# A change to a kernel

A Trainium2 kernel in raw Bass. Each change is traced through the code before it is run; then its result is given, and at the end why.

## The inputs

From the reference program:

~~~python
D_MODEL = 1024
BATCH = 1
SEQ = 256
DEPTH = 2
DEC_BATCH = 1
DEC_SEQ = 2048
PAST_LEN = 128
GRID_W = 64
HEAD_DIM = 64
EPS = 1e-6
NEG = -1e30
NA_HEADS = 8
NA_WIN_H = 8
NA_WIN_W = 16
WB_HEADS = 8
WB_KV_HEADS = 2
WB_WINDOW = 128
WB_BLOCK = 128
T5_BUCKETS = 32
T5_MAX_DIST = 128
MLA_HEADS = 16
MLA_Q_RANK = 256
MLA_KV_RANK = 128
MLA_NOPE = 64
MLA_ROPE = 32
MLA_V = 64
ROPE_THETA = 10000.0
MLA_QBLOCK = 128
NA_W = NA_HEADS * HEAD_DIM
WB_QW = WB_HEADS * HEAD_DIM
WB_KVW = WB_KV_HEADS * HEAD_DIM
EVEN_MIX = NA_W + WB_QW
EVEN_IN = 3 * NA_W + WB_QW + 2 * WB_KVW + EVEN_MIX
ODD_MIX = MLA_HEADS * MLA_V
ODD_IN = MLA_Q_RANK + MLA_KV_RANK + MLA_ROPE + ODD_MIX
N_EVEN = (DEPTH + 1) // 2
N_ODD = DEPTH // 2
kernel_name = "hybrid_natten_swa_mla_encoder"
_drawn_inputs = setup_inputs
def setup_inputs(seed: int = 0) -> dict:
    key = jax.random.key(seed)
    ks = jax.random.split(key, 21)
    D = D_MODEL
    def nrm(k, shape, s):
        return jax.random.normal(k, shape, jnp.float32) * s
    return {
        "x_prompt": nrm(ks[0], (BATCH, SEQ, D), 1.0),
        "x_sample": nrm(ks[1], (DEC_BATCH, DEC_SEQ, D), 1.0),
        "c_prompt": nrm(ks[2], (BATCH, D), 1.0),
        "c_sample": nrm(ks[3], (DEC_BATCH, D), 1.0),
        "ada_w": nrm(ks[4], (DEPTH, D, 3 * D), 0.5 * D ** -0.5),
        "ada_b": nrm(ks[5], (DEPTH, 3 * D), 0.02),
        "norm_g": 1.0 + nrm(ks[6], (DEPTH, D), 0.02),
        "t5_bias": nrm(ks[7], (T5_BUCKETS, WB_HEADS), 0.1),
        "ev_w_in": nrm(ks[8], (N_EVEN, D, EVEN_IN), D ** -0.5),
        "na_rpb": nrm(ks[9], (N_EVEN, NA_HEADS, 2 * NA_WIN_H - 1, 2 * NA_WIN_W - 1), 0.1),
        "wb_sink": nrm(ks[10], (N_EVEN, WB_HEADS), 0.5),
        "ev_w_out": nrm(ks[11], (N_EVEN, EVEN_MIX, D), EVEN_MIX ** -0.5),
        "mla_w_in": nrm(ks[12], (N_ODD, D, ODD_IN), D ** -0.5),
        "mla_q_norm": 1.0 + nrm(ks[13], (N_ODD, MLA_Q_RANK), 0.02),
        "mla_w_qb": nrm(ks[14], (N_ODD, MLA_Q_RANK, MLA_HEADS * (MLA_NOPE + MLA_ROPE)), MLA_Q_RANK ** -0.5),
        "mla_kv_norm": 1.0 + nrm(ks[15], (N_ODD, MLA_KV_RANK), 0.02),
        "mla_w_kvb": nrm(ks[16], (N_ODD, MLA_KV_RANK, MLA_HEADS * (MLA_NOPE + MLA_V)), MLA_KV_RANK ** -0.5),
        "mla_w_out": nrm(ks[17], (N_ODD, ODD_MIX, D), ODD_MIX ** -0.5),
        "final_g": 1.0 + nrm(ks[18], (D,), 0.02),
    }
def setup_inputs(seed=0):
    import zlib
    import numpy as np
    out = dict(_drawn_inputs(seed))
    spreads = {}
    factors = {'ada_b': 6.11,
     'norm_g': 8.0,
     't5_bias': 8.0,
     'na_rpb': 8.0,
     'wb_sink': 8.0,
     'mla_q_norm': 8.0,
     'mla_kv_norm': 8.0,
     'final_g': 2.9}
    for name, (base, spread) in spreads.items():
        noise = np.random.default_rng([zlib.crc32(name.encode()), seed]).standard_normal(out[name].shape)
        drawn = base * np.exp(spread * noise) if base else spread * noise
        out[name] = __import__('jax').numpy.asarray(drawn.astype(out[name].dtype))
    for name, factor in factors.items():
        out[name] = (out[name] * factor).astype(out[name].dtype)
    return out
~~~

## The kernel

This version passes the check below. Parts that the changes do not touch are left out, as marked.

~~~python
from collections import namedtuple
from contextlib import ExitStack
import numpy as np
import concourse.bass as bass
from concourse import mybir
FP32 = mybir.dt.float32
FP32R = mybir.dt.float32r
ALU = mybir.AluOpType
ACT = mybir.ActivationFunctionType
AX = mybir.AxisListType
P = 128
D = 1024
KT = D // P
SEQ_S, SEQ_P = 2048, 256
TOK = SEQ_S + SEQ_P
# ... lines 16 to 22 left out
HD = 64
GRID_W = 64
NA_R, NA_C = 15, 31
WIN_H, WIN_W = 8, 16
SKEW = 128
SKEW_LEFT = 32
WB_PITCH = 640
WB_LEFT = 128
RELS = 511
PAIRS = 8
BAND = 4 * GRID_W
NB_S = SEQ_S // BAND
NB = TOK // BAND
QC, KC = 16, 32
KEY_COL = (0, 8, 24, 32)
COL_TABLE = (0, 1, 1, 2)
OFFSETS = 12
# ... lines 40 to 43 left out
NKT = NT_S
# ... lines 45 to 56 left out
    for i, cb in enumerate((0, 1, 3)):
# ... lines 58 to 92 left out
def local_units():
# ... lines 94 to 97 left out
    for pair in range(PAIRS):
        for at in range(NB):
            for slot in range(4):
                if pair < PAIRS // 2:
                    window, (lo, hi), shift = False, band_keys[at], 0
                else:
                    _, lo, nk, shift = tile_keys[2 * at + slot // 2]
                    window, hi = True, lo + nk
# ... lines 106 to 109 left out
def dram_ap(base, offset, pattern):
    return bass.AP(tensor=base.tensor, offset=offset, ap=pattern)
PIECES = 6
EARLY = 4
class Modulation:
    def __init__(self, nc, a, m, ctx):
        sb = lambda n, s: ctx.enter_context(nc.sbuf_tensor(f"mod_{n}", s, FP32))
# ... lines 117 to 127 left out
    def keep_columns(self, n, src):
        l, piece = divmod(n, PIECES)
        at = slice(4 * (piece % 2), 4 * (piece % 2) + 4)
        src = src[:, 0:8].rearrange("p (f b) -> p f b", b=2)
# ... lines 132 to 134 left out
class LateModulation:
    NS = [n for n in range(2 * PIECES) if n >= EARLY]
    def __init__(self, mod):
        self.mod, self.nc, self.m = mod, mod.nc, mod.m
    def allocate(self, ctx):
        nc = self.nc
        sb = lambda n, s: ctx.enter_context(nc.sbuf_tensor(f"late_{n}", s, FP32))
        sem = lambda n: ctx.enter_context(nc.semaphore(f"late_{n}"))
# ... lines 143 to 147 left out
        self.bias_in, self.skewed = sem("bias_in"), sem("skewed")
# ... lines 149 to 154 left out
    def tables(self, act, n, k):
        a, m = self.mod.a, self.m
        if n == 1:
            act.dma_start(dram_ap(m.na_skew, k * P * 960, [[960, P], [1, 960]]), a["zero_rows"]).then_inc(self.skewed, 16)
        if (n, k) == (5, 0):
            act.wait_ge(self.skewed, 128)
            act.dma_start(dram_ap(m.na_skew, SKEW_LEFT - WIN_W + 1, [[GRID_W * SKEW, 8 * NA_R], [SKEW + 1, GRID_W], [1, NA_C]]),
                          dram_ap(a["na_rpb"], 0, [[NA_C, 8 * NA_R], [0, GRID_W], [1, NA_C]])).then_inc(self.skewed, 16)
        if (n, k) == (9, 0):
            act.dma_start(dram_ap(m.wb_skew, 1, [[P * WB_PITCH, 8], [WB_PITCH + 1, P], [1, RELS]]),
                          dram_ap(m.t5_dram, 0, [[RELS, 8], [0, P], [1, RELS]])).then_inc(self.skewed, 16)
    def load_quarter(self, sp, quarter):
# ... lines 167 to 169 left out
        sp.dma_start(self.w[:, x % 2], self.mod.a["ada_w"][self.NS[i]][:, 2 * x:2 * x + 2]).then_inc(self.w_in[x % 2], 16)
    def load(self, sp, n):
# ... lines 172 to 175 left out
        if part == 0:
            if i >= 1:
                sp.wait_ge(self.spread, 2 * i)
            sp.dma_start(self.rows[:], self.mod.bias_of(self.NS[i])).then_inc(self.bias_in, 16)
# ... lines 180 to 183 left out
    def weigh(self, dve, n, k):
        nc, (i, part) = self.nc, self.turn(n)
        if part in (0, 1):
# ... lines 187 to 195 left out
            else:
                dve.wait_ge(self.weighed, done - 1)
                nc.vector.scalar_tensor_tensor(acc, w, c, acc, ALU.mult, ALU.add).then_inc(self.weighed, 1)
        if part == 2 and k == self.GATHER + 1:
            dve.wait_ge(self.bias_in, 16 * (i + 1))
            dve.wait_ge(self.gathered, i + 1)
            nc.vector.tensor_tensor(self.rows[:], self.ps[0:2], self.rows[:], ALU.add).then_inc(self.biased, 1)
        if part == 2 and self.NS[i] % PIECES < 4 and k == self.KEEP:
            dve.wait_ge(self.spread, 2 * i + 2)
            self.mod.keep_columns(self.NS[i], self.ps).then_inc(self.kept, 2)
    def gather(self, pe, n, k):
# ... lines 207 to 217 left out
        if k == self.SPREAD:
            pe.wait_ge(self.biased, i + 1)
            if columns:
                self.mod.spread_columns(self.ps, self.rows).then_inc(self.spread, 2)
            else:
                nc.tensor.matmul(self.ps[:], self.mod.pick[:, 0], self.rows[:], start=True, stop=True).then_inc(self.spread, 1)
        if k == self.SPREAD2 and not columns:
            pe.wait_ge(self.kept, 2 * i + 1)
            nc.tensor.matmul(self.ps[:], self.mod.pick[:, 1], self.rows[:], start=True, stop=True).then_inc(self.spread, 1)
# ... lines 227 to 236 left out
def start_stage(nc, a, m, mod, first_w):
    RING = 2
# ... lines 239 to 241 left out
    with ExitStack() as ctx:
        sb = lambda n, s: ctx.enter_context(nc.sbuf_tensor(f"st_{n}", s, FP32))
        sem = lambda n: ctx.enter_context(nc.semaphore(f"st_{n}"))
# ... lines 245 to 262 left out
        row_done, row_read, spread_done, piece_done = sem("row"), sem("row_read"), sem("spread"), sem("piece")
# ... lines 264 to 271 left out
        def _(sp):
# ... lines 273 to 280 left out
            for dst, src in smalls:
                sp.dma_start(dst[:], src).then_inc(small_in, 16)
# ... lines 283 to 295 left out
        def _(act):
# ... lines 297 to 315 left out
            nc.scalar.activation(mod.silu_c[:], c_cols[:], ACT.Silu).then_inc(silu_done, 1)
# ... lines 317 to 323 left out
        def _(pe):
            def spread(n):
# ... lines 326 to 328 left out
                mod.spread_columns(spread_ps, rows[:, n % 2]).then_inc(spread_done, 1)
# ... lines 330 to 351 left out
        def _(dve):
# ... lines 353 to 357 left out
            def keep(n):
                dve.wait_ge(spread_done, n + 1)
                mod.keep_columns(n, spread_ps).then_inc(piece_done, 1)
# ... lines 361 to 376 left out
            nc.vector.memset(mod.unit[:], 0.0).then_inc(const_done, 1)
# ... lines 378 to 396 left out
def project_stage(nc, a, m, name, passes, late=None, first_w=None):
    RING = 3
# ... lines 399 to 401 left out
    ITEMS = []
# ... lines 403 to 409 left out
    item_of = {it: i for i, it in enumerate(ITEMS)}
# ... lines 411 to 415 left out
    before = [sum(tiles[:n]) for n in range(len(RUNS) + 1)]
# ... lines 417 to 419 left out
    with ExitStack() as ctx:
        sb = lambda n, s, d=FP32: ctx.enter_context(nc.sbuf_tensor(f"{name}_{n}", s, d))
        sem = lambda n: ctx.enter_context(nc.semaphore(f"{name}_{n}"))
# ... lines 423 to 426 left out
        ps = [ctx.enter_context(nc.psum_tensor(f"{name}_ps{i}", [P, CH], FP32)) for i in range(BANKS)]
        raw_in = m.first_w_in if first_w else sem("raw_in")
        hi_done, lo_done, step_done, result_done = sem("hi"), sem("lo"), sem("step"), sem("result")
        if late:
            late.allocate(ctx)
        stored = [sem(f"stored{i}") for i in range(2)]
        block = ctx.enter_context(nc.Block())
        def parts(i):
# ... lines 435 to 439 left out
            slot = (n * KT + k) % RING
            return m.hT[:, k, c0:c0 + w], x_hi[:, slot, 0:w], x_lo[:, slot, 0:w]
        @block.sync
        def _(sp):
            def weights(p):
                if p >= 1:
                    sp.wait_ge(lo_done, item_of["w", p - 1, KT - 1] + 1)
                sp.dma_start(w_raw[:, :, 0:cols_of[p]], passes[p][0]).then_inc(raw_in, 16)
# ... lines 448 to 450 left out
            for n, (p, c) in enumerate(RUNS):
                if late:
                    late.load(sp, n)
                for f in range(tiles[n]):
                    sp.wait_ge(result_done, evacuated[before[n] + f])
                    dst = passes[p][4](f, c)
                    src = result[:, f, 0:width(n, f)]
                    if len(dst.shape) == 3:
                        src = src.rearrange("p (j d) -> p j d", d=dst.shape[-1])
# ... lines 460 to 469 stand in the diff
                for k in range(KT):
                    if late:
                        late.gather(pe, n, k)
                    pe.wait_ge(lo_done, item_of["x", n, k] + 1)
                    _, x_h, x_l = parts(item_of["x", n, k])
                    for f in range(tiles[n]):
                        e = before[n] + f
# ... lines 477 to 482 left out
                        else:
                            cut = slice((f - turned[n]) * P, (f - turned[n] + 1) * P)
                            w_h, w_l = w_h[:, passes[p][1]:cols_of[p]], w_l[:, passes[p][1]:cols_of[p]]
                            terms = ((x_h[:, cut], w_h), (x_h[:, cut], w_l), (x_l[:, cut], w_h))
                        for i, (lhsT, rhs) in enumerate(terms):
# ... lines 488 to 491 left out
        def _(act):
            def evacuate(n):
                _, _, func, scale, _, banded = passes[RUNS[n][0]]
                act.wait_ge(step_done, KT * (n + 1))
                if n >= 1:
                    act.wait_ge(stored[(n - 1) % 2], stores[n - 1])
# ... lines 498 to 506 left out
            for i, (kind, n, k) in enumerate(ITEMS):
                if kind == "w":
                    act.wait_ge(raw_in, 16 * (n + 1))
                elif n * KT + k >= RING:
# ... lines 511 to 515 left out
                if late and kind == "x":
                    late.keep_gate(act, n, k)
                    late.tables(act, n, k)
            evacuate(len(RUNS) - 1)
        @block.vector
        def _(dve):
            for i in range(len(ITEMS)):
                src, hi, lo = parts(i)
                dve.wait_ge(hi_done, i + 1)
                nc.vector.tensor_tensor(lo, src, hi.bitcast(FP32), ALU.subtract).then_inc(lo_done, 1)
                if late and ITEMS[i][0] == "x":
                    late.weigh(dve, *ITEMS[i][1:])
def layer0_passes(a, m):
    columns = lambda dst: lambda f, c: dst[f, :, CHUNKS[c][0]:CHUNKS[c][0] + CHUNKS[c][1]]
    w = a["ev_w"]
    passes = []
    for i, (dst, func, scale) in enumerate(((m.na_q, ACT.Copy, -HD ** -0.5), (m.na_k, ACT.Copy, 1.0), (m.na_g, ACT.Silu, 1.0),
                                            (m.wb_q, ACT.Copy, -HD ** -0.5), (m.wb_g, ACT.Silu, 1.0))):
        passes.append((w[i], 4 * P, func, scale, columns(dst), i == 0))
    passes.append((w[5], 0, ACT.Copy, 1.0, lambda f, c: m.na_v[:, (4 * c + f) * P:(4 * c + f + 1) * P].rearrange("j p d -> p j d"), False))
    key = columns(m.wb_k.rearrange("g d (o t) -> o (g d) t", o=1))
    value = lambda f, c: m.wb_v[:, :, 4 * c + f].rearrange("j p d -> p j d")
    passes.append((a["wb_w_kv"], P, ACT.Copy, 1.0, lambda f, c: key(0, c) if f == 0 else value(f - 1, c), False))
    return passes
# ... lines 540 to 545 stand in the diff
    U = len(UNITS)
    NL = 2
    TL = 4
    SB = 4
    KEY0 = 8
    W = KEY0 + 3 * P
    groups_of = [[u.group for u in UNITS if u.pair == pair] for pair in range(PAIRS)]
    mixed_to = [2 * (g + 1) for g in range(UNITS[-1].group + 1)]
    first_of = {}
    for i, u in enumerate(UNITS):
        first_of.setdefault(u.pair, i)
    with ExitStack() as ctx:
        sb = lambda n, s: ctx.enter_context(nc.sbuf_tensor(f"lc_{n}", s, FP32))
        sem = lambda n: ctx.enter_context(nc.semaphore(f"lc_{n}"))
# ... lines 560 to 573 stand in the diff
        sink = [sb(f"sink{i}", [P, 1]) for i in range(PB)]
        biased, probs, probsT = sb("biased", [P, 3, W]), sb("probs", [P, TL + 1, W]), sb("probsT", [P, 2, 3 * P])
        negpeak, total, rtotal = sb("negpeak", [P, U]), sb("total", [P, U]), sb("rtotal", [P, U])
# ... lines 577 to 583 stand in the diff
        probsT_done, pv_done, mixed_done = sem("probsT"), sem("pv"), sem("mixed")
# ... lines 585 to 595 stand in the diff
                pp, kv = pair % PB, (pair - 4) // 2
                if pair >= PB:
                    sp.wait_ge(mixed_done, mixed_to[groups_of[pair - PB][-1]])
                src = m.na_q[pair] if pair < 4 else m.wb_q[pair - 4]
                for h in range(2):
                    rows = slice(h * HD, (h + 1) * HD)
# ... lines 602 to 615 stand in the diff
                        sp.dma_start(kT[pp][rows], m.wb_k[kv]).then_inc(qk_in[pp], 16)
                        for e in range(2):
                            off = (((pair - 4) * 2 + h) * P + e * HD) * WB_PITCH + WB_LEFT
                            sp.dma_start(raw_w[pp][rows, e], dram_ap(m.wb_skew, off, [[WB_PITCH, HD], [1, 3 * P]]))\
# ... lines 620 to 636 stand in the diff
            for pair in range(PB):
                load(pair)
            for pair in range(PAIRS):
                groups_ = sorted(set(groups_of[pair]))
                cuts = [0, NB] if pair < PAIRS - 1 else [0, NB - 2, NB]
                for lo, hi in zip(cuts, cuts[1:]):
                    sp.wait_ge(mixed_done, mixed_to[groups_[hi - 1]])
                    sp.dma_start(m.mixT[pair, :, lo * BAND:hi * BAND], mixed[pair % PB][:, lo * BAND:hi * BAND])\
                      .then_inc(stored[pair % PB], 16)
                if pair + PB < PAIRS:
                    load(pair + PB)
            for pp in range(PB):
                sp.wait_ge(stored[pp], so_far(STORES, PAIRS - PB + pp))
# ... lines 650 to 663 stand in the diff
                        if made:
                            pool.wait_ge(table_done, made)
                        nc.gpsimd.tensor_tensor(table[pp], mask[:], raw[pp][:], ALU.subtract).then_inc(table_done, 1)
                        made += 1
                else:
                    for e in range(2):
                        for table, c in ((full, 0), (head, P)):
                            pool.wait_ge(table_done, made)
                            nc.gpsimd.tensor_tensor(table[pp][:, e, KEY0:W - c], mask_window[:, e, c:3 * P], raw_w[pp][:, e, c:3 * P],
                                                    ALU.subtract).then_inc(table_done, 1)
                            pool.wait_ge(table_done, made + 1)
                            nc.gpsimd.tensor_tensor(table[pp][:, e, KEY0 - 1:KEY0], zero[:], sink[pp][:], ALU.subtract)\
                              .then_inc(table_done, 1)
                            made += 2
        @block.tensor
        def _(pe):
            def score(i):
                u = UNITS[i]
                pp, n = u.pair % PB, u.nk * P
# ... lines 683 to 689 stand in the diff
                    pe.wait_ge(biased_done, i - SB + 1)
                dst = score_ps[i % SB][:, KEY0:KEY0 + n]
                lhsT = q[pp][:, 4 * u.at + u.slot].rearrange("p h x -> p (h x)")
                if u.window:
                    rhs = kT[pp][:, u.k0 * P:u.k0 * P + n]
                else:
                    rhs = kT[pp][:, u.k0 * BAND:(u.k0 + u.nk) * BAND].rearrange("p (r c) -> p r c", c=GRID_W)\
                        [:, :, KEY_COL[u.slot]:KEY_COL[u.slot] + KC]
                nc.tensor.matmul(dst, lhsT, rhs, start=True, stop=True).then_inc(scores_done, 1)
            def transpose(i):
                u = UNITS[i]
# ... lines 701 to 703 left out
                for j in range(u.nk):
# ... lines 705 to 707 left out
            def weigh(i):
                u = UNITS[i]
                pp = u.pair % PB
                if i == first_of[u.pair]:
                    pe.wait_ge(vg_in[pp], so_far(VG, u.pair))
                if u.slot == 0 and u.group >= 2:
                    pe.wait_ge(mixed_done, mixed_to[u.group - 2])
                pe.wait_ge(probsT_done, i + 1)
                for j in range(u.nk):
                    lhsT = v_w[pp][:, u.k0 + j] if u.window else v[pp][:, u.slot, u.k0 + j]
                    last = nc.tensor.matmul(out_ps[u.group % 2][:, u.slot * P:(u.slot + 1) * P], lhsT, probsT[:, i % 2, j * P:(j + 1) * P],
                                            start=(j == 0), stop=(j == u.nk - 1))
                last.then_inc(pv_done, 1)
            for i in range(U + TL + 1):
                if i < U:
                    score(i)
                if 0 <= i - TL < U:
                    transpose(i - TL)
                if 0 <= i - TL - 1 < U:
# ... lines 727 to 732 stand in the diff
                    n = UNITS[t].nk * P
                    act.wait_ge(transposed, t + 1)
                    if t >= 2:
                        act.wait_ge(pv_done, t - 1)
                    nc.scalar.activation(probsT[:, t % 2, 0:n], probsT_ps[t % 2][:, 0:n], ACT.Copy).then_inc(probsT_done, 1)
                if i < U:
                    cols = slice(KEY0 - UNITS[i].window, KEY0 + UNITS[i].nk * P)
                    act.wait_ge(biased_done, i + 1)
                    if i > TL:
                        act.wait_ge(transposed, i - TL)
                    nc.scalar.activation(probs[:, i % (TL + 1), cols], biased[:, i % 3, cols], ACT.Exp,
                                         bias=negpeak[:, i:i + 1], scale=-1.0, accum_out=total[:, i:i + 1]).then_inc(exp_done, 1)
        @block.vector
        def _(dve):
            def bias(i):
# ... lines 748 to 753 stand in the diff
                    table = (head if u.shift else full)[pp][:, u.slot % 2, cols]
                else:
                    at = 4 if u.at in (0, NB_S) else 0
                    table = (inner if u.nk == 3 else edge)[pp][:, COL_TABLE[u.slot], at:at + 4 * u.nk]\
                        .rearrange("p o c -> p (o c)")
                into, scores = biased[:, i % 3, cols], score_ps[i % SB][:, cols]
                dve.wait_ge(scores_done, i + 1)
# ... lines 761 to 767 left out
            def normalise(i):
                at = probs[:, i % (TL + 1), KEY0:KEY0 + UNITS[i].nk * P]
                dve.wait_ge(recip_done, i + 1)
                nc.vector.tensor_scalar(at, at, rtotal[:, i:i + 1], None, ALU.mult).then_inc(probs_done, 1)
            def mix(i):
                u = UNITS[i]
                pp, src = u.pair % PB, out_ps[u.group % 2]
                if u.group == groups_of[u.pair][0]:
                    dve.wait_ge(vg_in[pp], so_far(VG, u.pair))
                    if u.pair >= PB:
                        dve.wait_ge(stored[pp], so_far(STORES, u.pair - PB))
                dve.wait_ge(pv_done, i + 1)
                for h in range(2):
                    rows, cols = slice(h * HD, (h + 1) * HD), slice(u.at * BAND, (u.at + 1) * BAND)
                    if u.window:
                        view = lambda x: x[rows, cols].rearrange("p (s x) -> p s x", s=4)
                        picked = src[rows, :].rearrange("p (s h x) -> p s h x", s=4, h=2)[:, :, h]
                    else:
                        view = lambda x: x[rows, cols].rearrange("p (r b c) -> p r b c", r=4, b=4)
# ... lines 787 to 792 stand in the diff
                if 0 <= i - NL < U:
                    invert(i - NL)
                if i < U:
                    bias(i)
                if 0 <= i - NL < U:
                    normalise(i - NL)
                m_ = i - TL - 2
                if 0 <= m_ < U and UNITS[m_].closes:
                    mix(m_)
def output_stage(nc, a, m, layer):
    final = layer == 1
    name = f"o{layer}"
    RAW, XR = 3, 3
    ITEMS = [("mix", 0)] + [("w", k) for k in range(KT)] + [("mix", t) for t in range(1, NT)]
    item_of = {it: i for i, it in enumerate(ITEMS)}
    SR = 2 if final else XR
    with ExitStack() as ctx:
        sb = lambda n, s, d=FP32: ctx.enter_context(nc.sbuf_tensor(f"{name}_{n}", s, d))
        sem = lambda n: ctx.enter_context(nc.semaphore(f"{name}_{n}"))
        ps = lambda n, s: ctx.enter_context(nc.psum_tensor(f"{name}_{n}", s, FP32))
        w_hi, w_lo = sb("w_hi", [P, KT, D], FP32R), sb("w_lo", [P, KT, D], FP32R)
        mix_hi, mix_lo = sb("mix_hi", [P, 2, D], FP32R), sb("mix_lo", [P, 2, D], FP32R)
        raw = sb("raw", [P, RAW, D])
# ... lines 816 to 827 left out
        hi_done, lo_done = sem("hi"), sem("lo")
# ... lines 829 to 831 left out
        stored = [sem(f"stored{i}") for i in range(SR)]
# ... lines 833 to 836 left out
        def parts(i):
            kind, at = ITEMS[i]
            return (w_hi[:, at], w_lo[:, at]) if kind == "w" else (mix_hi[:, at % 2], mix_lo[:, at % 2])
        @block.sync
        def _(sp):
            def load_item(i):
                kind, at = ITEMS[i]
                if i >= RAW:
                    sp.wait_ge(lo_done, i - RAW + 1)
                if kind == "w":
                    sp.dma_start(raw[:, i % RAW], w_dram[:, at]).then_inc(raw_in[i % RAW], 16)
# ... lines 848 to 851 left out
            def load_x(t):
                if t >= XR:
                    sp.wait_ge(xn_done, t - XR + 1)
                    if not final:
                        sp.wait_ge(stored[t % SR], 16 * (t // SR))
# ... lines 857 to 862 left out
            if final:
                sp.dma_start(final_g[:], dram_ap(a["final_g"], 0, [[0, P], [1, D]])).then_inc(g_in, 16)
            for t in range(NT):
# ... lines 866 to 868 left out
                if not final:
                    sp.wait_ge(x_done, t + 1)
                    sp.dma_start(tile_of(m.x1, t), x[:, t % XR]).then_inc(stored[t % SR], 16)
                else:
                    sp.wait_ge(xn_done, t + 1)
                    sp.dma_start(a["y"][t], xn[:, t % 2]).then_inc(stored[t % SR], 16)
            for r in range(SR):
                sp.wait_ge(stored[r], 16 * len(range(r, NT, SR)))
        @block.tensor
        def _(pe):
# ... lines 879 to 885 left out
            for t in range(NT):
                pe.wait_ge(lo_done, item_of["mix", t] + 1)
                if t >= 2:
                    pe.wait_ge(gated_done, t - 1)
                for k in range(KT):
                    if t == 0:
                        pe.wait_ge(lo_done, item_of["w", k] + 1)
# ... lines 893 to 904 left out
        def _(act):
            def round_item(i):
                kind, at = ITEMS[i]
                if kind == "mix" and at >= 2:
                    act.wait_ge(out_done, at - 1)
                act.wait_ge(raw_in[i % RAW], 16 * (i // RAW + 1))
                nc.scalar.activation(parts(i)[0], raw[:, i % RAW], ACT.Copy).then_inc(hi_done, 1)
# ... lines 912 to 922 left out
        def _(dve):
            def subtract_item(i):
                hi, lo = parts(i)
                dve.wait_ge(hi_done, i + 1)
                nc.vector.tensor_tensor(lo, raw[:, i % RAW], hi.bitcast(FP32), ALU.subtract).then_inc(lo_done, 1)
# ... lines 928 to 937 left out
            for t in range(NT):
# ... lines 939 to 953 left out
                if final:
                    if t >= 2:
                        dve.wait_ge(stored[t % 2], 16 * (t // 2))
# ... lines 957 to 965 left out
def latent_stage(nc, a, m):
    with ExitStack() as ctx:
        sb = lambda n, s, d=FP32: ctx.enter_context(nc.sbuf_tensor(f"lt_{n}", s, d))
        sem = lambda n: ctx.enter_context(nc.semaphore(f"lt_{n}"))
# ... lines 970 to 986 left out
        lat_done, rope_done, raw_done, sq_done = sem("lat"), sem("rope"), sem("raw"), sem("sq")
# ... lines 988 to 993 left out
        def _(sp):
            sp.dma_start(w_lat[:], a["mla_w_lat"]).then_inc(lat_in, 16)
            for dst, src in ((w_rope, "mla_w_rope"), (rope, "rope_k"), (gain, "lat_gain")):
                sp.dma_start(dst[:], a[src]).then_inc(w_in, 16)
# ... lines 998 to 1073 left out
def mla_stage(nc, a, m):
# ... lines 1075 to 1078 left out
    UNITS = [(0, 0)] + [(1 + x, k) for x in range(2) for k in range(NKT)]
# ... lines 1080 to 1084 left out
    QCOLS, RING, BANKS = 12 * P, 3, 6
# ... lines 1086 to 1136 left out
    with ExitStack() as ctx:
        sb = lambda n, s, d=FP32: ctx.enter_context(nc.sbuf_tensor(f"ml_{n}", s, d))
        sem = lambda n: ctx.enter_context(nc.semaphore(f"ml_{n}"))
# ... lines 1140 to 1172 left out
        S = {n: sem(n) for n in names.split()}
# ... lines 1174 to 1200 left out
        def _(sp):
# ... lines 1202 to 1206 left out
            def keep(e):
                kind, c, f = TILES[e]
                c0, n = CHUNKS[c]
                done = kept[group_of[e][0] % RING]
                if kind == "turned":
                    sp.wait_ge(pool_out, by_pool[e])
                    for half in range(2):
                        sp.dma_start(dram_ap(m.q_turned, (4 * f * ROPE + half * 16) * TOK + c0, [[ROPE * TOK, 4], [TOK, 16], [1, n]]),
                                     place(e)[half * HD:(half + 1) * HD, 0:n]).then_inc(done, 16)
                    return
                sp.wait_ge(act_out, by_act[e])
                if kind == "value":
                    sp.dma_start(m.v_heads[c0 // P + f // 2, :, f % 2 * CH:(f % 2 + 1) * CH], place(e)).then_inc(done, 16)
                else:
                    dst = m.q_nope if kind == "plain" else m.k_nope
                    sp.dma_start(dst[f, :, c0:c0 + n], place(e)[:, 0:n]).then_inc(done, 16)
# ... lines 1223 to 1226 left out
            def load_kq(H):
                j, s = divmod(H, 2)
                if H:
                    sp.wait_ge(lo_done, NS * (H - 1) + NS_KQ)
                sp.dma_start(k_raw[:], m.k_nope[j, s * HD:(s + 1) * HD]).then_inc(kq_in, 16)
                sp.dma_start(q_raw[0:HD], m.q_nope[j, s * HD:(s + 1) * HD]).then_inc(kq_in, 16)
                sp.dma_start(q_raw[HD:MLA_K], m.q_turned[j, s]).then_inc(kq_in, 16)
            def load_v(H):
                j, s = divmod(H, 2)
                if H:
                    sp.wait_ge(lo_done, NS * H)
                sp.dma_start(v_raw[:], v_of_head[j, s]).then_inc(v_in, 16)
            def load_key_rows(h):
                sp.dma_start(k_hi[h][HD:MLA_K].bitcast(FP32), m.kr_dram[0]).then_inc(kr_in, 16)
                sp.dma_start(k_lo[h][HD:MLA_K].bitcast(FP32), m.kr_dram[1]).then_inc(kr_in, 16)
# ... lines 1242 to 1268 left out
            def finish(H, g):
# ... lines 1270 to 1272 left out
                sp.dma_start(gate[:, 0:w], m.gateT[j, s * HD:(s + 1) * HD, t0:t0 + w]).then_inc(gate_in, 16)
                sp.wait_ge(copied, i + 1)
                sp.dma_start(sum_cols[:, 0:COLS[g]], osum(g)[HD:HD + 1, 0:w]).then_inc(sum_in, 16)
# ... lines 1276 to 1278 left out
                sp.dma_start(spread[:, 0:w], dram_ap(m.sums, g * QW, [[0, HD], [1, w]])).then_inc(spread_in, 16)
                sp.wait_ge(gated_done, i + 1)
                sp.dma_start(m.mixT[j, s * HD:(s + 1) * HD, t0:t0 + w], out[:, 0:w]).then_inc(stored, 16)
# ... lines 1282 to 1295 left out
            sp.wait_ge(stored, 16 * NG * HEADS)
# ... lines 1297 to 1352 left out
        def _(pe):
            def mm(dst, lhsT, rhs, start, stop):
                return nc.tensor.matmul(dst, lhsT, rhs, start=start, stop=stop)
            def peak(H, i):
                kind, t, c = PEAKS[i]
                s, dst = H % 2, aux[i % 2]
# ... lines 1359 to 1374 left out
            def project(e):
# ... lines 1376 to 1394 left out
                else:
                    for r in ((2,) if kind == "key" else (0, 1)):
                        at = 2 * QCOLS + f * P if kind == "key" else r * QCOLS + f * P + (D if kind == "turned" else 0)
# ... lines 1398 to 1402 left out
            def score(u, half):
                (H, n), dst = divmod(u, NU), scores[u % 2]
                s = H % 2
                if half == 0:
                    if n == 0:
                        pe.wait_ge(row_in[s], H // 2 * 32 + 32)
                        pe.wait_ge(lo_done, NS * H + NS_KQ)
# ... lines 1410 to 1422 left out
            def weigh(u, half):
                H, n = divmod(u, NU)
                s, (g, k) = H % 2, UNITS[n]
                if half == 0:
                    if n == 0:
                        pe.wait_ge(lo_done, NS * (H + 1))
# ... lines 1429 to 1538 left out
        def _(dve):
            def split(H, i):
# ... lines 1541 to 1543 left out
                if kind == "v":
                    dst = slice(c0 // P, (c0 + n) // P)
# ... lines 1546 to 1550 left out
                nc.vector.tensor_tensor(into, src, hi.bitcast(FP32), ALU.subtract).then_inc(lo_done, 1)
# ... lines 1552 to 1578 left out
            def join(H, g):
                i = H * NG + g
                dve.wait_ge(spread_in, 16 * (i + 1))
                if i:
                    dve.wait_ge(stored, 16 * i)
# ... lines 1584 to 1590 left out
            for e, (kind, c, f) in enumerate(TILES):
                n, p = CHUNKS[c][1], pass_of[e]
                if kind == "turned":
# ... lines 1594 to 1600 left out
                    for h in range(2):
                        src, dst = slice(h * HD, (h + 1) * HD), slice((1 - h) * HD, (2 - h) * HD)
# ... lines 1603 to 1630 left out
def build(nc, a):
    m = Mem()
    with ExitStack() as ctx:
        dram = lambda n, s: nc.dram_tensor(n, s, FP32, kind="Internal").ap()
        sb = lambda n, s: ctx.enter_context(nc.sbuf_tensor(n, s, FP32))
        m.na_skew = dram("na_skew", (8 * NA_R * GRID_W, SKEW))
        m.wb_skew = dram("wb_skew", (8 * P, WB_PITCH))
        m.t5_dram = dram("t5_dram", (8, RELS))
        m.na_q, m.na_k, m.na_g, m.wb_q, m.wb_g = [dram(f"{n}_dram", (4, P, TOK)) for n in ("na_q", "na_k", "na_g", "wb_q", "wb_g")]
        m.na_v = dram("na_v_dram", (4, TOK, P))
        m.wb_k, m.wb_v = dram("wb_k_dram", (2, HD, TOK)), dram("wb_v_dram", (2, P, NT, HD))
        m.mixT = dram("mixT", (PAIRS, P, TOK))
        m.gateT = dram("gateT", (PAIRS, P, TOK))
        m.kr_dram = dram("kr_dram", (2, ROPE, TOK))
        m.q_nope, m.k_nope = [dram(n, (PAIRS, P, TOK)) for n in ("q_nope", "k_nope")]
        m.q_turned, m.v_heads = dram("q_turned", (PAIRS, 2, ROPE, TOK)), dram("v_heads", (NT, P, D))
        m.sums = dram("sums", (3, QW))
        x1 = dram("x1", (TOK, D))
        m.x1 = groups(x1[0:SEQ_S], x1[SEQ_S:TOK])
# ... lines 1650 to 1655 stand in the diff
        m.shift = [sb(f"shift{l}", [P, KT, 2]) for l in range(2)]
        layer0 = ExitStack()
        m.gate = [layer0.enter_context(nc.sbuf_tensor("gate0", [P, 2, D], FP32, side="right")), sb("gate1", [P, 2, D])]
# ... lines 1659 to 1664 stand in the diff
                    start_stage(nc, a, m, mod, first_w)
                    project_stage(nc, a, m, "pr", layer0_passes(a, m), LateModulation(mod), first_w)
            local_stage(nc, a, m)
            with nc.sbuf_tensor("hT1", [P, KT, TOK], FP32) as hT:
                m.hT = hT
                output_stage(nc, a, m, 0)
                layer0.close()
                m.qlat = latents.enter_context(nc.sbuf_tensor("qlat", [P, 2, TOK], FP32, side="right"))
                m.kvlat = latents.enter_context(nc.sbuf_tensor("kvlat", [P, TOK], FP32, side="right"))
# ... lines 1674 to 1725 left out
~~~

## The check

Each version is built for the chip and then run in the instruction-level simulator with its race detector on. The run must end, and the outputs must be finite and agree with the reference within bounds. A version can fail by a data race, a semaphore race, a deadlock, NaN or inf, wrong values, a read of memory that it has not written, or a refusal by the build. The simulator fills memory that was never written with NaN and refuses most reads of bytes that still belong to an earlier tile. The race detector takes semaphore waits and drains, with what follows from them, as order. Queue order serves between TensorE's matmuls and transposes, except in the row-tile case below; on another engine it does not order a compute instruction's write after an earlier compute instruction's read, whatever the distance. It also counts as data races, when nothing orders them, two engines on one PSUM bank and 32-partition quadrant, reads included; two matmuls from different row tiles of one tiling mode into one bank and quadrant; and two Pool instructions in which different Q7 cores both read or both write the same 16 partitions, the cores being counted from each operand's start partition. A wait on an engine's compute instruction covers its earlier compute instructions. Most reads of SBUF or PSUM bytes last written under another tensor's name are refused, padding included.

## Change 1, to the kernel above

~~~diff
--- before.py
+++ after.py
@@ -460,10 +460,16 @@
                     sp.dma_start(dst, src).then_inc(stored[n % 2], 16)
                 if c == 1 and p + 2 < len(passes):
                     weights(p + 2)
+                if late and (p, c) == (len(passes) - 2, 2):
+                    sp.wait_ge(lo_done, item_of["w", p + 1, KT - 1] + 1)
+                    sp.wait_ge(late.skewed, 160)
+                    load_raw(sp, late.mod.a, m, m.first_tables[0], 0, m.bias_in)
+                    for dst, src in zip(m.first_tables[1:], ("mask_edge", "mask_inner")):
+                        sp.dma_start(dst[:], late.mod.a[src]).then_inc(m.bias_in, 16)
             for n in range(len(RUNS) - 2, len(RUNS)):
                 sp.wait_ge(stored[n % 2], stores[n])
             if late:
-                sp.wait_ge(late.skewed, 160)
+                sp.wait_ge(m.bias_in, 16 * 26)
         @block.tensor
         def _(pe):
             for n, (p, c) in enumerate(RUNS):
@@ -540,6 +546,14 @@
 def layer1_passes(a, m):
     columns = lambda p: lambda f, c: m.gateT[4 * p + f, :, CHUNKS[c][0]:CHUNKS[c][0] + CHUNKS[c][1]]
     return [(a["mla_w_gate"][p], 4 * P, ACT.Silu, 1.0, columns(p), False) for p in range(2)]
+def load_raw(sp, a, m, raw, pair, done):
+    for i, cb in enumerate((0, 1, 3)):
+        for h in range(2):
+            for r in range(4):
+                off = (((pair * 2 + h) * NA_R + 3 - r) * GRID_W + cb * QC) * SKEW + SKEW_LEFT + KEY_COL[cb]
+                p0 = h * HD + r * QC
+                sp.dma_start(raw[p0:p0 + QC, i], dram_ap(m.na_skew, off, [[SKEW, QC], [GRID_W * SKEW, OFFSETS], [1, KC]]))\
+                  .then_inc(done, 16)
 def local_stage(nc, a, m):
     PB = 2
     UNITS = local_units()
@@ -560,14 +574,15 @@
         ps = lambda n, s: ctx.enter_context(nc.psum_tensor(f"lc_{n}", s, FP32))
         q = [sb(f"q{i}", [P, TOK // HD, 2, HD]) for i in range(PB)]
         kT, gT = [[sb(f"{n}{i}", [P, TOK]) for i in range(PB)] for n in ("k", "g")]
+        first_raw, mask_edge, mask_inner = m.first_tables
+        first_tables = sb("first_tables", [P, 3, 3, OFFSETS, KC])
         v = [sb(f"v{i}", [P, 4, NB, P]) for i in range(PB)]
         v_w = [x[:, 0:2].rearrange("p c b d -> p (c b) d") for x in v]
         mixed = [sb(f"mixed{i}", [P, TOK]) for i in range(PB)]
-        raw = [sb(f"raw{i}", [P, 3, OFFSETS, KC]) for i in range(PB)]
+        raw = [first_raw] + [sb(f"raw{i}", [P, 3, OFFSETS, KC]) for i in range(1, PB)]
         tables = [[sb(f"table{k}{i}", [P, 3 * W]) for i in range(PB)] for k in range(2)]
         edge, inner = [[x[:, 0:9 * P].rearrange("p (i o c) -> p i o c", i=3, o=OFFSETS) for x in t] for t in tables]
         full, head = [[x[:, 0:2 * W].rearrange("p (h c) -> p h c", h=2) for x in t] for t in tables]
-        mask_edge, mask_inner = sb("mask_edge", [P, 3, OFFSETS, KC]), sb("mask_inner", [P, 3, OFFSETS, KC])
         mask_window = sb("mask_window", [P, 2, 3 * P])
         zero = sb("zero", [P, 1])
         raw_w = [x[:, 0:2].rearrange("p h o c -> p h (o c)") for x in raw]
@@ -577,7 +592,8 @@
         score_ps = [ps(f"score{i}", [P, CH]) for i in range(SB)]
         probsT_ps = [ps(f"probsT_ps{i}", [P, CH]) for i in range(2)]
         out_ps = [ps(f"out{i}", [P, CH]) for i in range(2)]
-        bias_in, qk_in, vg_in, stored = [[sem(f"{n}{i}") for i in range(PB)] for n in ("bias_in", "qk_in", "vg_in", "stored")]
+        qk_in, vg_in, stored = [[sem(f"{n}{i}") for i in range(PB)] for n in ("qk_in", "vg_in", "stored")]
+        bias_in = [m.bias_in, sem("bias_in1")]
         zeroed, cleared, table_done = sem("zeroed"), sem("cleared"), sem("table")
         scores_done, biased_done, exp_done = sem("scores"), sem("biased"), sem("exp")
         recip_done, probs_done, transposed = sem("recip"), sem("probs"), sem("transp")
@@ -585,11 +601,19 @@
         block = ctx.enter_context(nc.Block())
         VG = lambda pair: 16 * (17 if pair < 4 else 3)
         QK = lambda pair: 16 * (3 if pair < 4 else 4)
-        BIAS = lambda pair: 16 * (24 if pair < 4 else 6)
+        BIAS = lambda pair: 16 * (24 if pair < 4 else 7 if pair == 4 else 6)
         so_far = lambda size, pair: sum(size(p) for p in range(pair % PB, pair + 1, PB))
-        MASKS = 16 * 3
+        MASKS = 16 * 2
         STORES = lambda pair: 16 * (1 if pair < PAIRS - 1 else 2)
         TABLES = np.cumsum([2] * 4 + [8] * 4).tolist()
+        def load_values(queue, pair):
+            pp = pair % PB
+            for cb in range(4):
+                for r in range(4):
+                    off = (pair * TOK + r * GRID_W + KEY_COL[cb]) * P
+                    queue.dma_start(v[pp][r * KC:(r + 1) * KC, cb], dram_ap(m.na_v, off, [[P, KC], [BAND * P, NB], [1, P]]))\
+                         .then_inc(vg_in[pp], 16)
+            queue.dma_start(gT[pp][:], m.na_g[pair]).then_inc(vg_in[pp], 16)
         @block.sync
         def _(sp):
             def load(pair):
@@ -602,14 +626,8 @@
                     sp.dma_start(q[pp][rows, :, h], src[rows].rearrange("p (u x) -> p u x", x=HD)).then_inc(qk_in[pp], 16)
                 if pair < 4:
                     sp.dma_start(kT[pp][:], m.na_k[pair]).then_inc(qk_in[pp], 16)
-                    for i, cb in enumerate((0, 1, 3)):
-                        for h in range(2):
-                            for r in range(4):
-                                off = (((pair * 2 + h) * NA_R + 3 - r) * GRID_W + cb * QC) * SKEW + SKEW_LEFT + KEY_COL[cb]
-                                p0 = h * HD + r * QC
-                                sp.dma_start(raw[pp][p0:p0 + QC, i],
-                                             dram_ap(m.na_skew, off, [[SKEW, QC], [GRID_W * SKEW, OFFSETS], [1, KC]]))\
-                                  .then_inc(bias_in[pp], 16)
+                    if pair:
+                        load_raw(sp, a, m, raw[pp], pair, bias_in[pp])
                 else:
                     for h in range(2):
                         rows = slice(h * HD, (h + 1) * HD)
@@ -620,17 +638,11 @@
                               .then_inc(bias_in[pp], 16)
                         sp.dma_start(sink[pp][rows], dram_ap(a["wb_sink"], (pair - 4) * 2 + h, [[0, HD], [1, 1]]))\
                           .then_inc(bias_in[pp], 16)
-                if pair == 0:
-                    for dst, src in ((mask_edge, "mask_edge"), (mask_inner, "mask_inner"), (mask_window, "mask_window")):
-                        sp.dma_start(dst[:], a[src]).then_inc(bias_in[0], 16)
-                if pair < 4:
-                    for cb in range(4):
-                        for r in range(4):
-                            off = (pair * TOK + r * GRID_W + KEY_COL[cb]) * P
-                            sp.dma_start(v[pp][r * KC:(r + 1) * KC, cb], dram_ap(m.na_v, off, [[P, KC], [BAND * P, NB], [1, P]]))\
-                              .then_inc(vg_in[pp], 16)
-                    sp.dma_start(gT[pp][:], m.na_g[pair]).then_inc(vg_in[pp], 16)
-                else:
+                if pair == 4:
+                    sp.dma_start(mask_window[:], a["mask_window"]).then_inc(bias_in[pp], 16)
+                if 0 < pair < 4:
+                    load_values(sp, pair)
+                if pair >= 4:
                     for h in range(2):
                         sp.dma_start(v_w[pp][:, :, h * HD:(h + 1) * HD], m.wb_v[kv]).then_inc(vg_in[pp], 16)
                     sp.dma_start(gT[pp][:], m.wb_g[pair - 4]).then_inc(vg_in[pp], 16)
@@ -650,14 +662,15 @@
         @block.gpsimd
         def _(pool):
             nc.gpsimd.memset(zero[:], 0.0).then_inc(zeroed, 1)
-            for n in range(2 * PB):
-                pp, h = divmod(n, 2)
-                pool.wait_ge(zeroed, n + 1)
-                nc.gpsimd.memset(q[pp][HD * (1 - h):HD * (2 - h), :, h], 0.0).then_inc(zeroed, 1)
-            pool.wait_ge(zeroed, 1 + 2 * PB)
+            pool.wait_ge(zeroed, 1)
             made = 0
             for pair in range(PAIRS):
                 pp = pair % PB
+                if pair == 1:
+                    pool.wait_ge(table_done, made)
+                    for h in range(2):
+                        nc.gpsimd.memset(q[1][HD * (1 - h):HD * (2 - h), :, h], 0.0).then_inc(zeroed, 1)
+                        pool.wait_ge(zeroed, 2 + h)
                 pool.wait_ge(bias_in[pp], so_far(BIAS, pair) + (MASKS if pp == 0 else 0))
                 if pair < 4:
                     for table, mask in ((edge, mask_edge), (inner, mask_inner)):
@@ -683,7 +696,9 @@
                 if i == first_of[u.pair]:
                     pe.wait_ge(qk_in[pp], so_far(QK, u.pair))
                     if i == 0:
-                        pe.wait_ge(zeroed, 1 + 2 * PB)
+                        pe.wait_ge(cleared, SB + 2)
+                    if u.pair == 1:
+                        pe.wait_ge(zeroed, 3)
                 if i < SB:
                     pe.wait_ge(cleared, i + 1)
                 else:
@@ -727,6 +742,7 @@
                     weigh(i - TL - 1)
         @block.scalar
         def _(act):
+            load_values(act, 0)
             for i in range(U + TL):
                 t = i - TL
                 if 0 <= t < U:
@@ -748,6 +764,8 @@
                 u = UNITS[i]
                 pp, n = u.pair % PB, u.nk * P
                 if i == first_of[u.pair]:
+                    dve.wait_ge(table_done, TABLES[u.pair] - (u.nk < 3 and not u.window))
+                elif not u.window and (u.at, u.slot) == (1, 0):
                     dve.wait_ge(table_done, TABLES[u.pair])
                 cols = slice(KEY0 - u.window, KEY0 + n)
                 if u.window:
@@ -787,6 +805,8 @@
                         picked = src[rows, :].rearrange("p (b h r c) -> p b h r c", b=4, h=2, r=4)[:, :, h]\
                             .rearrange("p b r c -> p r b c")
                     nc.vector.tensor_tensor(view(mixed[pp]), picked, view(gT[pp]), ALU.mult).then_inc(mixed_done, 1)
+            for h in range(2):
+                nc.vector.memset(q[0][HD * (1 - h):HD * (2 - h), :, h], 0.0).then_inc(cleared, 1)
             for b in range(SB):
                 nc.vector.memset(score_ps[b][:, 0:KEY0], 0.0).then_inc(cleared, 1)
             for i in range(U + TL + 3):
@@ -1650,6 +1670,7 @@
         a["x"] = groups(a["x_sample"], a["x_prompt"])
         a["y"] = [a["y_sample"][t * P:(t + 1) * P] for t in range(NT_S)] + \
                  [a["y_prompt"][t * P:(t + 1) * P] for t in range(NT - NT_S)]
+        m.bias_in = ctx.enter_context(nc.semaphore("lc_bias_in0"))
         m.ident = sb("ident_sb", [P, P])
         m.eps = sb("eps", [P, 1])
         m.gain = [sb(f"gain{l}", [P, KT, 2]) for l in range(2)]
@@ -1659,6 +1680,9 @@
         with ExitStack() as latents:
             with nc.sbuf_tensor("hT0", [P, KT, TOK], FP32) as hT:
                 m.hT = hT
+                with ExitStack() as ahead:
+                    m.first_tables = [ahead.enter_context(nc.sbuf_tensor(f"lc_{n}", [P, 3, OFFSETS, KC], FP32))
+                                      for n in ("raw0", "mask_edge", "mask_inner")]
                 with nc.sbuf_tensor("pr_w_raw", [P, KT, CH], FP32) as first_w, ExitStack() as kept:
                     m.first_w_in = kept.enter_context(nc.semaphore("pr_raw_in"))
                     mod = Modulation(nc, a, m, kept)
~~~

### Trace

1. Hunks in order.
- project_stage sync: after run (len(passes)-2, 2), two waits, 24 `load_raw` DMAs and 2 mask DMAs on `m.bias_in`; the tail wait becomes `m.bias_in` >= 416.
- New function `load_raw`, holding the skew loop.
- local_stage buffers: `first_tables` reserves [P,3,3,12,32]; `raw[0]`, `mask_edge` and `mask_inner` come from `m.first_tables`.
- Semaphores: `bias_in[0]` is `m.bias_in`.
- Counts: `BIAS(4)` is 7*16 and `MASKS` is 32; new `load_values(queue, pair)`.
- SP `load`: no raw for pair 0, `mask_window` at pair 4, `load_values` only for pairs 1 to 3.
- Pool: the `q[1]` memsets move before pair 1's tables; the `q[0]` memsets leave Pool.
- PE: waits `cleared` 6 at i=0 and `zeroed` 3 at pair 1.
- ACT: `load_values(act, 0)` first.
- DVE: split `table_done` wait; `q[0]` memsets before the score clears.
- build: `m.bias_in`, and `m.first_tables` allocated in an `ahead` stack that closes at once.

2. Where do the early tables lie? `hT0` takes 8*2304*4 = 73728 B from base B. Each early table is 3*12*32*4 = 4608 B, so three cover B+73728 to B+87552. `ahead` closes and `pr_w_raw` of 8*512*4 = 16384 B takes the same start, covering all three. The tables therefore share bytes with the weight staging buffer and with no other project buffer.

3. Does local_stage reserve the same place? `hT0` is closed by then. The first allocations are `q`, 2*(36*2*64*4) = 36864 B, and `kT`/`gT`, 4*2304*4 = 36864 B. The sum is 73728 B, so `lc_first_tables` of 13824 B starts at B+73728, exactly over the tables. Before, two raws and two masks took 18432 B; now it is 13824 + 4608 = 18432 B, so the total does not grow. The handles outlive their context; their addresses are fixed by the allocation, and nothing printed refuses such use.

4. Can the DMAs overwrite weights still in use? The condition is p=5, c=2 of seven passes. SP waits `lo_done` at `item_of["w", 6, KT-1] + 1`. DVE's subtract reads `w_raw` and waits `hi_done`, which follows ACT's read, so both reads of the last weights precede the wait. No `weights(7)` exists, since `p + 2 < len(passes)` fails at p=5. No later write of `w_raw` occurs, and this overlap closes.

5. Can SP's wait on pass 6 weights hang, with stores and `late.load` behind it? The order of ITEMS is left out. The printed line `weights(p + 2)` at c == 1 already makes SP wait for `lo_done` of `item_of["w", p + 1, KT-1]`: at p=4, c=1 it waits for pass 5's weights. The new wait is the same relation one run later, when SP has issued more work. The pass 6 weights themselves were issued at (4,1). The printed schedule thus supports such a wait, though the last pass's placement is unseen.

6. Is `na_skew` complete? `late.skewed` gets 8*16 at n=1, 16 at n=5 and 16 at n=9, so 160 is the full total, and run (5,2) comes well after n=9. With five chunks it is n=27. The Trainium skill's DMA page says only a full count means all data landed; 160 is full. The table DMAs count 24 + 2 = 26, matching `16 * 26` at the tail.

7. Names: the bytes were `pr_w_raw`, then the DMAs write them as `lc_raw0`, `lc_mask_edge`, `lc_mask_inner`. Pool reads `raw[0][:]` and both masks under those names. `load_raw` writes for each i all 128 partitions: h*64 + r*16 for h in 0..1, r in 0..3. `lc_first_tables` itself is never read.

8. `bias_in[0]` counts. Pair 0: Pool waits 384 + 32 = 416. Pair 2 adds 24 DMAs: total 50, wait 768 + 32 = 800 = 50*16. Pair 4: 4 raw_w, 2 sinks, 1 mask make 7, so 57; the wait is 880 + 32 = 912 = 57*16. Pair 6: 63, wait 1008. `load(2)` waits `mixed_done` for pair 0's last group, whose biases followed the Pool tables, so increments of different pairs do not mix. `bias_in[1]` never had masks.

9. DVE's earlier start. Pool makes `edge` (`table_done` 1) then `inner` (2). For pair 0, unit at=0 has rows 0 to 3 with an eight-row window from row 0, giving two bands, so the wait is 2-1 = 1 and the table is `edge`. Does any unit read `inner` too early? Slots 1 to 3 of at=0 still use `edge`; at=1, slot 0 takes the `elif` and waits 2. Pair 3 waits 7, then 8. Window pairs get the full value because `not u.window` is false. Later reuse of `inner[0]` and `raw[0]` waits on the end of pair 0, after that second wait.

10. Zero halves of `q`. DVE memsets `q[0][64:128,:,0]` and `q[0][0:64,:,1]`; SP's DMAs write the opposite halves, so nothing overlaps. `cleared` reaches 2 + 4 = 6 and PE waits `SB + 2` = 6 at i=0. The old `cleared >= i + 1` for i=0..3 would alone now be met by the q memsets, but the first wait already covers all score clears. DVE's own read of the cleared columns goes through `scores_done`, after that PE wait.

11. Pool's `q[1]` memsets use 64 partitions, so Q7 cores are counted from partition 64 in one and 0 in the other. Does the first meet pair 0's table writes by other cores? `pool.wait_ge(table_done, made)` with made=2 comes first. After h=0 Pool waits 2, after h=1 it waits 3, before pair 1's tables. The `zero` memset is covered by `zeroed` 1. PE's pair 1 score waits `zeroed` 3. The check asks for order between such instructions; each wait is there.

12. Values for pair 0. ACT issues 16 + 1 DMAs to `vg_in[0]`, matching `VG(0)` = 17*16. PE's `weigh` and DVE's `mix` wait for it. SP issues `load_values(sp, 2)` only after pair 0 is mixed, so two queues on one semaphore are ordered. `v[0]`, `gT[0]` have no other writer for pair 0. ACT is an HWDGE issuer, and the DMAs touch only DRAM and SBUF. The change adds no wait to ACT's loop behind them.

13. `mask_window` lands at pair 4 before its first read: Pool's wait of 912 counts it. Pair 5 and later find it in place, as Pool handles pairs in order.

14. Weighing: the riskiest access is the early table DMA into the weight staging bytes; it closes on `sp.wait_ge(lo_done, item_of["w", p + 1, KT - 1] + 1)` and on the 73728 B match of the two layouts. All counts agree. What remains open is the unseen item order and use of closed handles. The forecast is a pass.

Verdict before the run: it passes the check (chance of passing: 83 in 100).

### Result

The version passed the check. It also gave the right result on a Trainium2 chip.

## Why change 1 passed

A near version failed with a data race:

~~~text
RaceCondition: Single-core race (core 0)
READ(lc_table10) without proper synchronization with prior op WRITE(lc_table10) which is Pool instruction #8, but this READ is only synchronized with Pool instructions through #7.
Prior Instruction I-7156 :  PL TensorTensor wait:S[lc_table]>=1 out=[dt.float32@lc_table10_set:[[1176, 128], [1, 1152]]] in=[dt.float32@lc_mask_inner_set:[[1152, 128], [1, 1152]], dt.float32@lc_raw0_set:[[1152, 128], [1, 1152]]] op=AluOpType.subtract  update:S[lc_table]++1
[cut]
~~~

From that version to this one:

~~~diff
--- before.py
+++ after.py
@@ -766,5 +766,5 @@
                 if i == first_of[u.pair]:
                     dve.wait_ge(table_done, TABLES[u.pair] - (u.nk < 3 and not u.window))
-                elif not u.window and u.nk == 3 and UNITS[i - 1].nk < 3 and u.at == 2:
+                elif not u.window and (u.at, u.slot) == (1, 0):
                     dve.wait_ge(table_done, TABLES[u.pair])
                 cols = slice(KEY0 - u.window, KEY0 + n)
~~~

The easiest place to break is DVE's start on a pair after one table instead of two. For a non-window pair, Pool makes `edge`, then `inner`, each adding 1 to `table_done`. At the pair's first unit DVE waits for `TABLES[u.pair] - (u.nk < 3 and not u.window)`, which is 1 for pair 0, so only `edge` is covered. The first read of `inner` is at band 1, slot 0: rows 4 to 7 with the eight-row window reach from row 0 to row 10, three bands, so `u.nk == 3`. The line `elif not u.window and (u.at, u.slot) == (1, 0)` waits for the full value there.

The near version asked for `u.nk == 3 and UNITS[i - 1].nk < 3 and u.at == 2`. The step from two bands to three falls at band 1; units of band 2 follow units with `nk` 3, so the wait never fired. The message fits: `lc_table10` is `inner` of slot 0, and its writer carries `wait:S[lc_table]>=1`, the second table. The read was ordered through Pool #7 only, likely the `edge` write. The message does not name the reading instruction; it is likely the bias of band 1, slot 0.

The rule comes from the message: a read of what another engine wrote needs a wait that covers its writer. Before the change, DVE waited for the full `TABLES[u.pair]` at the pair's first unit.

The trace in hindsight. The forecast was right. Step 9 decided it: it set the wait at 1 for `edge`, asked whether any unit reads `inner` too early, and closed that on the `elif` at band 1, slot 0. Step 14 named another access as riskiest, the early DMA into the staging bytes; step 4 closed that one. One remark in step 10 is false, though nothing rests on it: the two `q` memsets alone meet `cleared >= i + 1` only for i=0 and i=1. For i=2 and i=3 the count also needs the clears of score banks 0 and 1, and still does not cover the unit's own bank. The wait for 6 at i=0 covers all of it, as the step says. Steps 5 and 14 rested on the left-out order of `ITEMS`, and steps 3 and 14 on use of tensors whose context had closed. The pass settles both doubts: the build accepts the handles and SP's wait is met. The recounts hold: 73728 bytes on both sides, and `bias_in[0]` waits of 416, 800, 912 and 1008.

To carry over. When one wait for several tables is split so that a consumer starts on the first, find the first loop trip that reads each later table, and check by hand that the new wait's condition is true on exactly that trip or an earlier one.
